# A change to a kernel

A Trainium2 kernel in Tile for eight cores. Each change is traced through the code before it is run; then its result is given, and at the end why.

## The inputs

From the reference program:

~~~python
D_MODEL = 1024
BATCH = 1
SEQ = 512
DEPTH = 1
CHUNK = 64
ATT_HEADS = 8
ATT_KV_HEADS = 2
HEAD_DIM = 64
WINDOW = 128
WIN_CHUNKS = WINDOW // CHUNK
ATT_WIDTH = ATT_HEADS * HEAD_DIM
KV_WIDTH = ATT_KV_HEADS * HEAD_DIM
SSD_INNER = D_MODEL
SSD_HEAD_DIM = 64
SSD_HEADS = SSD_INNER // SSD_HEAD_DIM
SSD_GROUPS = 2
SSD_STATE = 64
CONV_WIDTH = 4
SSD_CONV_DIM = SSD_INNER + 2 * SSD_GROUPS * SSD_STATE
DT_MIN = 0.001
DT_MAX = 0.1
N_EXPERT_GROUPS = 4
EXPERTS_PER_GROUP = 8
N_EXPERTS = N_EXPERT_GROUPS * EXPERTS_PER_GROUP
TOP_K_INNER = 2
D_FF_EXPERT = 256
PLE_DIM = 256
LN_EPS = 1e-5
RMS_EPS = 1e-5
DN_ALPHA = (2 * DEPTH) ** 0.25
DN_BETA = (8 * DEPTH) ** -0.25
NEG_INF = -1e30
IN_PROJ_DIM = ATT_WIDTH + 2 * KV_WIDTH + SSD_INNER + SSD_CONV_DIM + SSD_HEADS + 2 * D_MODEL
kernel_name = 'hybrid_swa_ssd_hmoe_deepnorm'
~~~

## The kernel

This version passes the check below. Parts that the changes do not touch are left out, as marked.

~~~python
import numpy as np
import ml_dtypes
from concourse import mybir
import concourse.bass as bass
BF = mybir.dt.bfloat16
F32 = mybir.dt.float32
AF = mybir.ActivationFunctionType
OP = mybir.AluOpType
AX = mybir.AxisListType
C8 = ("core_a", "core_b", "hbm")
GROUPS = [list(range(8))]
ALPHA = 2.0 ** 0.25
NEG = -1e30
CAP = 64
def input_shard_spec():
    exp = (None, ("core_a", "core_b"), "hbm", None, None)
    return {
# ... lines 18 to 23 left out
        "w_exp_gate": exp,
        "w_exp_up": exp,
        "w_exp_down": exp,
    }
def _consts():
    i = np.arange(128)
    ident = np.eye(128, dtype=np.float32)
# ... lines 31 to 34 left out
    maskneg = np.where(i[None, :] >= i[:, None], 0.0, NEG).astype(np.float32)
# ... lines 36 to 39 left out
    cb = np.concatenate([ident, uincl, ones, maskneg, ustrict, iota, sel.reshape(128, 256)], axis=1).astype(ml_dtypes.bfloat16)
    cf = np.concatenate([ident, np.roll(ident, 64, axis=1)], axis=1).astype(np.float32)
# ... lines 42 to 46 left out
    ab = np.stack([np.where(valid, -(2.0 ** -(h + 1)) * dist, NEG) for h in range(8)]).astype(np.float32)
    par = np.stack([np.broadcast_to(np.array([1.0 - h % 2, h % 2], np.float32), (128, 2)) for h in range(8)])
    ab = np.concatenate([ab, par], axis=2).astype(np.float32)
    return cb, cf, ab
def kernel(tc, ins, outs):
    E = mybir.EngineType
    with tc.manual_schedule(engines={E.Activation, E.PE, E.DVE, E.SP}):
        _body(tc, ins, outs)
def _body(tc, ins, outs):
    nc = tc.nc
    pid = nc.partition_id()
    grp = nc.snap(pid // 4) if hasattr(nc, "snap") else pid // 4
    cb_np, cf_np, ab_np = _consts()
    cb_d = nc.inline_tensor(cb_np, name="c_bf")
    cf_d = nc.inline_tensor(cf_np, name="c_f32")
    ab_d = nc.inline_tensor(ab_np, name="c_ab")
    wpool_cm = tc.tile_pool(name="w", bufs=1)
    pp_cm = tc.tile_pool(name="ps", bufs=8, space=bass.MemoryType.PSUM)
    with wpool_cm as W, pp_cm as PP:
        def ps(name, shape=(128, 512), dt=F32):
            return PP.tile(list(shape), dt, tag="ps", name=name)
        share = {"r2": "hT", "s3": "wp", "r3": "wa", "r4": "ws", "wed": "xx", "h2": "wg", "Pm": "MM", "PT": "LL", "xg": "sc",
                 "ysl": "rowm", "ga": "y2", "gs": "pe", "h1f": "pTs", "sg": "ho", "h1p": "dg", "sq": "qT", "yn": "kT",
                 "att": "xsT", "yw": "xdt", "s4": "sz", "pre": "thx", "s2": "thb", "h1b": "thz", "act": "Bt", "h1": "xp",
                 "pu": "Ct"}
        def sb(name, shape, dt=BF):
            return W.tile(list(shape), dt, name=name, tag="t_" + share.get(name, name))
        xx = sb("xx", [128, 2, 4, 1024])
        x, xn = xx[:, 0], xx[:, 1]
        xv = ins["x"][0].rearrange("(b p) d -> p b d", p=128)
        cb = sb("cb", [128, cb_np.shape[1]])
        cf = sb("cf", [128, cf_np.shape[1]], F32)
        va = sb("va", [16, 128])
        vr = sb("vr", [34, 128])
        cbr = sb("cbr", [1, 256])
        srow = sb("srow", [1, 8])
        sd, ad, gd = nc.sync.dma_start, nc.scalar.dma_start, nc.gpsimd.dma_start
        rowv = lambda ap, k: ap.rearrange("(k p) -> k p", k=k)
# ... lines 85 to 97 stand in the diff
        sd(out=srow[:, 2:4], in_=ins["a_log"][:, :])
        sd(out=srow[:, 4:6], in_=ins["d_skip"][:, :])
        sd(out=srow[:, 6:7], in_=ins["sinks"][:, :])
        sd(out=vr[8:10, :], in_=ins["b_gate"][0])
        sd(out=vr[10:18, :], in_=rowv(ins["ssd_norm_w"][0], 8))
        sd(out=vr[18:26, :], in_=rowv(ins["ln1_w"][0], 8))
        sd(out=vr[26:34, :], in_=rowv(ins["ln1_b"][0], 8))
        sd(out=cbr[:, 0:128], in_=cbv[bass.ds(pid * 128, 128)].unsqueeze(0))
        sd(out=cbr[:, 128:256].rearrange("o (u c) -> o u c", u=2), in_=cbv[1024:1280].rearrange("(o u g c) -> o u g c", o=1, u=2, g=2)[:, :, bass.ds(grp, 1), :].squeeze(2))
        ident, uincl, ones_b = (cb[:, 128 * j:128 * (j + 1)] for j in range(3))
        ux = cb[:, 128:640]
        maskneg, ustr = cb[:, 640:768], cb[:, 768:896]
        iota = cb[:, 896:896 + CAP]
        sel = cb[:, 896 + CAP:896 + CAP + 256].rearrange("p (b t) -> p b t", b=4)
        identf, swapf = (cf[:, 128 * j:128 * (j + 1)] for j in range(2))
        wi = ins["w_in"][0].rearrange("(k p) c -> p k c", p=128)
        wp = sb("wp", [128, 4, 8, 128])
# ... lines 115 to 124 stand in the diff
        ab = sb("ab", [128, 258], F32)
        sd(out=ab[:], in_=ab_d[bass.ds(pid, 1)].squeeze(0))
# ... lines 127 to 136 stand in the diff
            big(wg[:, j], wi[:, :, bass.ds(pid * 128 + 3088 + 1024 * j, 128)])
        wa = sb("wa", [128, 4, 1024])
        big(wa[:], ins["w_out_attn"][0].rearrange("(r p) c -> p r c", p=128))
        ws = sb("ws", [128, 8, 1024])
# ... lines 141 to 224 stand in the diff
            rows[nm] = sb("row_" + nm, [128, 512])
        for c in range(2):
            cs = slice(512 * c, 512 * c + 512)
            hs = slice(64 * c, 64 * c + 64)
            gd(out=xo[hs, :], in_=ins["x"][0][bass.ds(pid * 64, 64), cs])
            for nm in ("ln0_w", "ln0_b"):
                gd(out=rows[nm][hs, :], in_=ins[nm][cs].partition_broadcast(64))
        wrb = sb("wrb", [128, 8, 36])
        gd(out=wrb[:, :, 0:4], in_=ins["w_router_group"][0].rearrange("(k p) c -> p k c", p=128))
        gd(out=wrb[:, :, 4:36], in_=ins["w_router_expert"][0].rearrange("(k p) c -> p k c", p=128))
        rb = sb("rb", [1, 36])
        gd(out=rb[:, 0:4], in_=ins["b_router_group"][:, :])
        gd(out=rb[:, 4:36], in_=ins["b_router_expert"][:, :])
        for nm in ("ln1_w", "ln1_b", "ln2_w", "ln2_b"):
            for c in range(2):
                gd(out=rows[nm][64 * c:64 * c + 64, :], in_=ins[nm][0, 512 * c:512 * c + 512].partition_broadcast(64))
        brow = sb("brow", [1, 1024])
# ... lines 242 to 258 stand in the diff
        dtt = sb("dtt", [128, 4, 2], F32)
# ... lines 260 to 282 stand in the diff
        for c in range(3):
            for i in range(2):
                nc.tensor.matmul(pac[:, c + 1:4, :], ones_b, dAb[:, i, c:c + 1, :].to_broadcast([128, 3 - c, 2]), start=False, stop=(c == 2 and i == 1), skip_group_check=True)
        nac = sb("nac", [128, 4, 2], F32)
        nc.vector.tensor_scalar(nac[:], pac[:], -1.0, None, OP.mult)
        prow = [ps("prow0"), ps("prow1")]
        for h in range(2):
            for c in range(4):
                for i in range(2):
                    nc.tensor.matmul(prow[h][:, 128 * c:512], dAb[:, i, c, h:h + 1].to_broadcast([128, 128]), ux[:, 0:512 - 128 * c], start=(c == 0 and i == 0), stop=(c == 3 and i == 1), skip_group_check=True)
        rowm = sb("rowm", [128, 2, 4, 128], F32)
        LL = sb("LL", [128, 2, 1280])
        offs = [0, 512, 896, 1152]
        for h in range(2):
            nc.vector.tensor_tensor(rowm[:, h], prow[h][:].rearrange("p (b l) -> p b l", b=4), maskneg.unsqueeze(1).to_broadcast([128, 4, 128]), OP.add)
        def decay(h):
            for q in range(4):
                if q < 3:
# ... lines 301 to 383 stand in the diff
                nc.tensor.transpose(pT2[:, 2 * i, :], pe[:, i, 0:128], ident)
# ... lines 385 to 417 stand in the diff
            nc.tensor.transpose(ppo[:, k, :], po[:, 128 * k:128 * k + 128], ident[0:64, 0:64])
        nc.vector.tensor_copy(pob[:], ppo[:])
        wr = sb("wr", [128, 8, 36], F32)
        wrl = sb("wrl", [128, 8, 36], F32)
        nc.vector.tensor_copy(wr[:], wrb[:])
        nc.vector.tensor_tensor(wrl[:], wr[:], vf[:, 34:42].unsqueeze(2).to_broadcast([128, 8, 36]), OP.mult)
# ... lines 424 to 427 left out
        pws = ps("pws", [64, 2, 36])
        for k in range(8):
            nc.tensor.matmul(pws[:, 0, :], onef[:], wrl[:, k, :], start=(k == 0), stop=(k == 7))
        for k in range(8):
            nc.tensor.matmul(pws[:, 1, :], vf[:, 42 + k:43 + k].to_broadcast([128, 64]), wr[:, k, :], start=(k == 0), stop=False)
# ... lines 433 to 436 left out
        def pair_stats(src, mv):
            st = sb("stp%d" % len(pair_n), [128, 12], F32)
            pair_n.append(1)
            nc.vector.bn_stats(st[:, 0:6], src)
            psw = ps("psw%d" % len(pair_n), [128, 6])
            nc.tensor.matmul(psw[:], swapf, st[:, 0:6], start=True, stop=True)
            nc.vector.tensor_copy(st[:, 6:12], psw[:])
            nc.vector.bn_aggr(mv, st[:])
        mvo = sb("mvo", [128, 2], F32)
# ... lines 446 to 452 stand in the diff
        sq = sb("sq", [128, 8, 64])
        nc.scalar.activation(sq[:], r1y[:], AF.Square)
        yw = sb("yw", [128, 8, 64])
        nc.vector.tensor_tensor(yw[:], r1y[:], vf[:, 26:34].unsqueeze(2).to_broadcast([128, 8, 64]), OP.mult)
        prs = ps("prs", [128, 2, 64])
        for g in range(2):
            for r in range(4):
                nc.tensor.matmul(prs[:, g, :], ones_b, sq[:, 4 * g + r, :], start=(r == 0), stop=(r == 3))
        rsn = sb("rsn", [128, 2, 64], F32)
        rstd_act(prs[:], rsn[:], scale=1.0 / 512)
        att = sb("att", [128, 4, 64])
        rpair = r1t[:].rearrange("p (r u) f -> p r u f", u=2)
        nc.vector.tensor_tensor(att[:], rpair[:, :, 0], rpair[:, :, 1], OP.add)
        yn = sb("yn", [128, 2, 4, 64])
        nc.vector.tensor_tensor(yn[:], yw[:].rearrange("p (g r) t -> p g r t", g=2), rsn[:].unsqueeze(2).to_broadcast([128, 2, 4, 64]), OP.mult)
        pya = ps("pya", [128, 8, 64])
# ... lines 469 to 471 left out
        pys = [ps("pys%d" % u, [128, 4, 64]) for u in range(2)]
# ... lines 473 to 479 left out
        nc.vector.scalar_tensor_tensor(v3(ga), r1g[:, :, 0:64], 1.0, pya[:], OP.add, OP.mult)
        for u in range(2):
            us = slice(4 * u, 4 * u + 4)
            nc.vector.scalar_tensor_tensor(v3(gs)[:, us], r1g[:, us, 64:128], 1.0, pys[u][:], OP.add, OP.mult)
            nc.vector.tensor_tensor(pre[:, us], v3(ga)[:, us], v3(gs)[:, us], OP.add)
        h1p = sb("h1p", [128, 512], F32)
        h1c = sb("h1c", [128, 512], F32)
# ... lines 487 to 489 left out
        rs1 = sb("rs1", [128, 1], F32)
        pm = ps("pm")
        for r in range(8):
            for c in range(2):
                nc.tensor.matmul(pm[64 * c:64 * c + 64, :], pre[:, r, :], wo[:, r, 512 * c:512 * c + 512], start=(r == 0), stop=(r == 7), skip_group_check=True)
        nc.vector.scalar_tensor_tensor(h1p[:], pm[:], 0.5, ho[:], OP.mult, OP.add)
        ph = ps("ph", [128, 4, 128])
# ... lines 497 to 499 left out
        nc.scalar.activation(h1f[:], ph[:], AF.Copy)
        pair_stats(h1p[:], mv1[:])
        rstd_act(mv1[:, 1:2], rs1[:])
        nc.vector.tensor_scalar(nmu[:], mv1[:, 0:1], -1.0, None, OP.mult)
        plg = ps("plg", [64, 36])
        for k in range(8):
# ... lines 506 to 512 stand in the diff
        s2m = sb("s2m", [64, 32])
        s2w = sb("s2w", [64, 32])
        with tc.collective(replica_groups=GROUPS, shared_outs=[r2[:], r2m[:], r2w[:]], sems=4) as cc:
# ... lines 516 to 522 stand in the diff
            t1 = sb("t1", [64, 16], F32)
            nc.vector.tensor_reduce(t1[:, 0:1], lg[:, 0:4], AX.X, OP.max)
            gm = sb("gm", [64, 4], F32)
            nc.vector.tensor_scalar(gm[:], lg[:, 0:4], t1[:, 0:1], NEG, OP.is_lt, OP.mult)
            el = sb("el", [64, 4, 8], F32)
            nc.vector.tensor_tensor(el[:], lg[:, 4:36].rearrange("p (g e) -> p g e", g=4), gm[:].unsqueeze(2).to_broadcast([64, 4, 8]), OP.add)
            elf = el[:].rearrange("p g e -> p (g e)")
            m8 = sb("m8", [64, 8], F32)
# ... lines 531 to 536 stand in the diff
            eg = sb("eg", [64, 4], F32)
            ex = sb("ex", [64, 32], F32)
            nc.scalar.activation(eg[:], lg[:, 0:4], AF.Exp, bias=t1[:, 1:2], accum_out=t1[:, 2:3])
            nc.scalar.activation(ex[:], elf, AF.Exp, bias=t1[:, 3:4])
            nc.scalar.activation(t1[:, 4:5], m8[:, 1:2], AF.Exp, bias=t1[:, 3:4])
            nc.scalar.preload_act_table_set("exp_and_others")
            nc.vector.tensor_scalar(t1[:, 5:6], t1[:, 4:5], 1.0, t1[:, 2:3], OP.add, OP.mult)
            nc.vector.reciprocal(t1[:, 6:7], t1[:, 5:6])
            nc.vector.scalar_tensor_tensor(s2w[:], ex[:], t1[:, 6:7], s2m[:], OP.mult, OP.mult)
            iw = cc.remote_dma_broadcast_einops(r2w[:], s2w[:], remote_sem=cc.sems[3], **AGP)
            cc.wait_inc(cc.sems[2], im, acquire=[r2m[:]])
            cc.wait_inc(cc.sems[0], i0, acquire=[r2[:, :, 0:512]])
            cc.wait_inc(cc.sems[1], i1, acquire=[r2[:, :, 512:1024]])
            cc.wait_inc(cc.sems[3], iw, acquire=[r2w[:]])
        nc.gpsimd.tensor_scalar(h1[:], h1c[:], rs1[:], None, OP.mult)
        nc.gpsimd.tensor_tensor(h1[:], h1[:], rows["ln1_b"][:], OP.add)
        h1b = sb("h1b", [128, 4, 128])
        phb = ps("phb", [128, 4, 128], BF)
        for k in range(4):
            nc.tensor.transpose(phb[:, k, :], s2[:, 128 * k:128 * k + 128], ident)
        nc.scalar.activation(h1b[:], phb[:], AF.Copy)
        pu = sb("pu", [128, 512])
        ppl = ps("ppl")
        for k in range(2):
# ... lines 561 to 566 stand in the diff
        nc.tensor.matmul(ppos[:], ustr, mk[:], start=True, stop=False, skip_group_check=True)
        for c in range(3):
            nc.tensor.matmul(ppos[:, c + 1:4, :], ones_b, mk[:, c:c + 1, :].to_broadcast([128, 3 - c, 4]), start=False, stop=(c == 2), skip_group_check=True)
        far = sb("far", [128, 4, 4], F32)
        nc.vector.tensor_scalar(far[:], mk[:], -1.0, -8192.0, OP.add, OP.mult)
        pos = sb("pos", [128, 4, 4], F32)
        nc.vector.tensor_tensor(pos[:], ppos[:], far[:], OP.add)
# ... lines 574 to 581 left out
        sgm = sb("sgm", [128, 2, CAP], F32)
        def moe_pass(first):
            for b in range(4):
                nc.vector.tensor_tensor(Pm[:, b], iota.unsqueeze(1).to_broadcast([128, 4, CAP]), pos[:, b, :].unsqueeze(2).to_broadcast([128, 4, CAP]), OP.is_equal)
            for k in range(0, 8, 2):
                pt = ps("pgx%d" % k, [128, 2, 4 * CAP])
                for kk in range(2):
                    for b in range(4):
                        nc.tensor.matmul(pt[:, kk, :], r2[:, b, 128 * (k + kk):128 * (k + kk) + 128], Pm[:, b].rearrange("p e c -> p (e c)"), start=(b == 0), stop=(b == 3))
                if k % 4 == 0:
                    nc.scalar.activation(xg[:, k:k + 2, :], pt[:], AF.Copy)
                else:
                    nc.vector.tensor_copy(xg[:, k:k + 2, :], pt[:])
            pPT = ps("pPT", [128, 8, 128], BF)
            for i in range(2):
                for b in range(4):
                    nc.tensor.transpose(pPT[:, 4 * i + b, :], Pm[:, b, 2 * i:2 * i + 2, :].rearrange("p e c -> p (e c)"), ident)
            nc.vector.tensor_copy(PT[:].rearrange("p i b t -> p (i b) t"), pPT[:])
            if first:
                nc.vector.tensor_copy(cmh[:], r2w[:, :, bass.ds(pid * 4, 4)])
            pw = ps("pw", [128, 2, 4])
# ... lines 603 to 608 left out
            for e in range(4):
                pgu = ps("pgu%d" % e, [128, 4, CAP])
                for t, w in ((0, weg), (1, weu)):
# ... lines 612 to 614 left out
                nc.scalar.activation(sgm[:], pgu[:, 0:2, :], AF.Tanh, scale=0.5)
                nc.vector.scalar_tensor_tensor(sgm[:], sgm[:], 1.0, pgu[:, 0:2, :], OP.add, OP.mult)
                nc.vector.tensor_tensor(act[:, e], sgm[:], pgu[:, 2:4, :], OP.mult)
            for c in range(2):
                for i in range(2):
                    pd = ps("pd%d%d" % (i, c))
                    for j in range(2):
                        e = 2 * i + j
                        for f in range(2):
                            nc.tensor.matmul(pd[64 * j:64 * j + 64, :], act[:, e, f, :], wed[:, e, f, 512 * c:512 * c + 512], start=(f == 0), stop=(f == 1), skip_group_check=True)
                    if i == 0:
                        nc.scalar.activation(ysl[:, i, 512 * c:512 * c + 512], pd[:], AF.Copy, scale=wsl[:, i:i + 1])
                    else:
                        nc.vector.tensor_scalar(ysl[:, i, 512 * c:512 * c + 512], pd[:], wsl[:, i:i + 1], None, OP.mult)
            for c in range(2):
                for b in range(4):
                    po_ = ps("po%d%d" % (b, c))
# ... lines 632 to 634 left out
                    if not first:
                        nc.vector.tensor_tensor(dst, dst, po_[:], OP.add)
                    elif b % 2 == 0:
                        nc.scalar.activation(dst, po_[:], AF.Copy)
# ... lines 639 to 666 left out
        with tc.collective(replica_groups=GROUPS, shared_outs=[r3[:]], sems=2) as cc:
            incs = [cc.remote_dma_broadcast_einops(r3[:, c], s3[:, c], remote_sem=cc.sems[c], rearrange="R (S a) b f -> S (R a) b f", sizes={"a": 16}) for c in range(2)]
            for c in range(2):
                cc.wait_inc(cc.sems[c], incs[c], acquire=[r3[:, c]])
# ... lines 671 to 683 left out
        with tc.collective(replica_groups=GROUPS, shared_outs=[r4[:]], sems=2) as cc:
            incs = [cc.remote_dma_broadcast_einops(r4[:, :, 512 * c:512 * c + 512], s4[64 * c:64 * c + 64, :], remote_sem=cc.sems[c], repeat="R (a b) f -> S (R a) b f", sizes={"b": 4}) for c in range(2)]
            for c in range(2):
                cc.wait_inc(cc.sems[c], incs[c], acquire=[r4[:, :, 512 * c:512 * c + 512]])
# ... lines 688 to 690 left out
~~~

## The check

Each version is built for the chip and then run in the instruction-level simulator with its race detector on. The run must end, and the outputs must be finite and agree with the reference within bounds. A version can fail by a data race, a semaphore race, a deadlock, NaN or inf, wrong values, a read of memory that it has not written, or a refusal by the build. The simulator fills memory that was never written with NaN and refuses most reads of bytes that still belong to an earlier tile. Tile gives a tile its slot at its first write; tiles of one tag take their slots in the order in which the code first writes them, while other ready work may be reordered; a deadlock over slots is found when the kernel is built. The race detector takes semaphore waits and drains, with what follows from them, as order. Queue order serves between TensorE's matmuls and transposes, except in the row-tile case below; on another engine it does not order a compute instruction's write after an earlier compute instruction's read, whatever the distance. It also counts as data races, when nothing orders them, two engines on one PSUM bank and 32-partition quadrant, reads included; two matmuls from different row tiles of one tiling mode into one bank and quadrant; and two Pool instructions in which different Q7 cores both read or both write the same 16 partitions, the cores being counted from each operand's start partition. A wait on an engine's compute instruction covers its earlier compute instructions. Most reads of SBUF or PSUM bytes last written under another tensor's name are refused, padding included.

## Change 1, to the kernel above

~~~diff
--- before.py
+++ after.py
@@ -85,13 +85,14 @@
         cw = ins["conv_w"][0]
         cbv = ins["conv_b"][0]
         ad(out=x[:, 0, :], in_=xv[:, 0, :])
+        sd(out=cb[:, 0:128], in_=cb_d[:, 0:128])
         sd(out=x[:, 1, :], in_=xv[:, 1, :])
         ad(out=x[:, 2, :], in_=xv[:, 2, :])
+        sd(out=va[0:8, :], in_=rowv(ins["ln0_w"][:], 8))
+        sd(out=va[8:16, :], in_=rowv(ins["ln0_b"][:], 8))
         sd(out=x[:, 3, :], in_=xv[:, 3, :])
         nc.scalar.preload_act_table_set("natural_log_exp_and_others")
-        sd(out=cb[:, 0:768], in_=cb_d[:, 0:768])
-        sd(out=va[0:8, :], in_=rowv(ins["ln0_w"][:], 8))
-        sd(out=va[8:16, :], in_=rowv(ins["ln0_b"][:], 8))
+        sd(out=cb[:, 128:768], in_=cb_d[:, 128:768])
         sd(out=vr[0:4, :], in_=cw[:, bass.ds(pid * 128, 128)])
         sd(out=vr[4:8, :].rearrange("j (u c) -> j u c", u=2), in_=cw[:, 1024:1280].rearrange("j (u g c) -> j u g c", u=2, g=2)[:, :, bass.ds(grp, 1), :].squeeze(2))
         sd(out=srow[:, 0:2], in_=ins["dt_bias"][:, :])
@@ -115,10 +116,10 @@
         wx, wbc, wqk, wz = (wp[:, j] for j in range(4))
         wvd = sb("wvd", [128, 8, 66])
         wg = sb("wg", [128, 2, 8, 128])
+        gd(out=wqk[:, :, 0:64], in_=wi[:, :, bass.ds(pid * 64, 64)])
+        gd(out=wqk[:, :, 64:128], in_=wi[:, :, bass.ds(grp * 64 + 512, 64)])
         gd(out=wvd[:, :, 64:66], in_=wi[:, :, bass.ds(pid * 2 + 3072, 2)])
         gd(out=wvd[:, :, 0:64], in_=wi[:, :, bass.ds(grp * 64 + 640, 64)])
-        gd(out=wqk[:, :, 0:64], in_=wi[:, :, bass.ds(pid * 64, 64)])
-        gd(out=wqk[:, :, 64:128], in_=wi[:, :, bass.ds(grp * 64 + 512, 64)])
         gd(out=wx, in_=wi[:, :, bass.ds(pid * 128 + 1792, 128)])
         for u in range(2):
             gd(out=wbc[:, :, 64 * u:64 * u + 64], in_=wi[:, :, bass.ds(grp * 64 + 2816 + 128 * u, 64)])
@@ -127,10 +128,10 @@
         sd(out=cf[:], in_=cf_d[:, :])
         sd(out=cb[:, 768:], in_=cb_d[:, 768:])
         flight = []
-        def big(out, in_):
+        def big(out, in_, depth=3, after=None):
             i = nc.sync.dma_start(out=out, in_=in_)
-            if len(flight) >= 3:
-                tc.add_manual_dep(i.ins, flight[-3].ins.name, mybir.DependencyInfo(mybir.DependencyClass.Sync, mybir.DependencyReason.DATA), reason="bounded prefetch")
+            for j in ([flight[-depth]] if len(flight) >= depth else []) + ([after] if after is not None else []):
+                tc.add_manual_dep(i.ins, j.ins.name, mybir.DependencyInfo(mybir.DependencyClass.Sync, mybir.DependencyReason.DATA), reason="bounded prefetch")
             flight.append(i)
         big(wz, wi[:, :, bass.ds(pid * 128 + 768, 128)])
         for j in range(2):
@@ -141,84 +142,6 @@
         wsv = ins["w_out_ssd"][0].rearrange("(r p) c -> p r c", p=128)
         for j in range(4):
             big(ws[:, 2 * j:2 * j + 2], wsv[:, 2 * j:2 * j + 2])
-        wo = sb("wo", [128, 8, 1024])
-        wov = ins["w_out"][0].rearrange("(r p) c -> p r c", p=128)
-        for j in range(4):
-            big(wo[:, 2 * j:2 * j + 2], wov[:, 2 * j:2 * j + 2])
-        wpl = sb("wpl", [128, 2, 1024])
-        big(wpl[:], ins["w_ple"][0].rearrange("(k p) c -> p k c", p=128))
-        weg = sb("weg", [128, 4, 8, 256])
-        weu = sb("weu", [128, 4, 8, 256])
-        for e in range(4):
-            big(weg[:, e], ins["w_exp_gate"][0, 0, e].rearrange("(k p) f -> p k f", p=128))
-            big(weu[:, e], ins["w_exp_up"][0, 0, e].rearrange("(k p) f -> p k f", p=128))
-        wpg = sb("wpg", [128, 8, 1024])
-        cn = sb("cn", [128, 8], F32)
-        nc.vector.memset(cn[:, 0:1], 1e-5)
-        one5 = sb("one5", [1, 512])
-        nc.vector.memset(one5[:], 1.0)
-        def rstd_act(var_ap, out_ap, scale=1.0):
-            nc.scalar.activation(out_ap, var_ap, AF.Ln, scale=scale, bias=cn[0:out_ap.shape[0], 0:1])
-            nc.scalar.activation(out_ap, out_ap, AF.Exp, scale=-0.5)
-        st0 = sb("st0", [128, 4, 2, 6], F32)
-        mv0 = sb("mv0", [128, 4, 2], F32)
-        rs0 = sb("rs0", [128, 4], F32)
-        sa0 = sb("sa0", [128, 2], F32)
-        hT = sb("hT", [128, 8, 512])
-        pT = [ps("pT%d" % u, [128, 2, 512], BF) for u in range(4)]
-        def stats0(b):
-            for c in range(2):
-                nc.vector.bn_stats(st0[:, b, c, :], x[:, b, 512 * c:512 * c + 512])
-            nc.vector.bn_aggr(mv0[:, b, :], st0[:, b].rearrange("p a c -> p (a c)"))
-        def norm0(b):
-            nc.vector.tensor_scalar(xn[:, b, :], x[:, b, :], mv0[:, b, 0:1], rs0[:, b:b + 1], OP.subtract, OP.mult)
-            for k in range(8):
-                nc.tensor.transpose(pT[k // 2][:, k % 2, 128 * b:128 * b + 128], xn[:, b, 128 * k:128 * k + 128], ident)
-        vf = sb("vf", [128, 56], F32)
-        pva = ps("pva", [128, 16], BF)
-        stats0(0)
-        rstd_act(mv0[:, 0, 1:2], rs0[:, 0:1])
-        nc.scalar.activation(xn[:, 2, :], x[:, 2, :], AF.Identity, accum_out=sa0[:, 0:1])
-        stats0(1)
-        rstd_act(mv0[:, 1, 1:2], rs0[:, 1:2])
-        nc.scalar.activation(xn[:, 2, :], x[:, 2, :], AF.Square, accum_out=sa0[:, 1:2])
-        norm0(0)
-        nc.tensor.transpose(pva[:], va[:], ident[0:16, 0:16])
-        norm0(1)
-        stats0(3)
-        nc.vector.tensor_copy(vf[:, 0:16], pva[:])
-        rstd_act(mv0[:, 3, 1:2], rs0[:, 3:4])
-        nc.vector.tensor_scalar(mv0[:, 2, :], sa0[:], 1.0 / 1024, None, OP.mult)
-        nc.vector.scalar_tensor_tensor(sa0[:, 0:1], mv0[:, 2, 0:1], mv0[:, 2, 0:1], mv0[:, 2, 1:2], OP.mult, OP.subtract)
-        nc.vector.tensor_scalar(mv0[:, 2, 1:2], sa0[:, 0:1], -1.0, 0.0, OP.mult, OP.max)
-        rstd_act(mv0[:, 2, 1:2], rs0[:, 2:3])
-        norm0(3)
-        norm0(2)
-        for k in range(8):
-            src = pT[k // 2][:, k % 2, :]
-            if k % 2 == 0:
-                nc.scalar.activation(hT[:, k, :], src, AF.Identity, scale=vf[:, k:k + 1], bias=vf[:, 8 + k:9 + k])
-            else:
-                nc.vector.tensor_scalar(hT[:, k, :], src, vf[:, k:k + 1], vf[:, 8 + k:9 + k], OP.mult, OP.add)
-        pvr = ps("pvr", [128, 34], BF)
-        nc.tensor.transpose(pvr[:], vr[:], ident[0:34, 0:34])
-        nc.vector.tensor_copy(vf[:, 16:50], pvr[:])
-        psr = ps("psr", [128, 7])
-        nc.tensor.matmul(psr[:], ones_b[0:1, :], srow[:, 0:7], start=True, stop=True)
-        sv = sb("sv", [128, 8], F32)
-        nc.vector.tensor_copy(sv[:, 0:2], psr[:, 0:2])
-        nc.scalar.activation(sv[:, 2:4], psr[:, 2:4], AF.Exp)
-        for h in range(2):
-            nc.vector.tensor_scalar(sv[64 * h:64 * h + 64, 4:5], psr[64 * h:64 * h + 64, 4 + h:5 + h], 0.25, None, OP.mult)
-        nc.vector.tensor_copy(sv[:, 6:7], psr[:, 6:7])
-        hbg = sb("hbg", [128, 2], F32)
-        nc.vector.tensor_scalar(hbg[:], vf[:, 24:26], 0.5, None, OP.mult)
-        dg = sb("dg", [128, 2, 4, 128])
-        for c in range(2):
-            for j in range(4):
-                nc.gpsimd.tensor_scalar(dg[:, c, j, :], ident, vf[:, 16 + 4 * c + j:17 + 4 * c + j], None, OP.mult)
-        sc = sb("sc", [128, 4, 256], F32)
-        nc.gpsimd.memset(sc[:, 0, 0:128], NEG)
         xo = sb("xo", [128, 512])
         rows = {}
         for nm in ("ln0_w", "ln0_b", "ln1_w", "ln1_b", "ln2_w", "ln2_b"):
@@ -242,17 +165,112 @@
         gd(out=brow[:], in_=ins["b_ple_gate"][0:1, :])
         po = sb("po", [64, 256])
         gd(out=po[:], in_=ins["p"][0, 0])
-        def proj(name, w):
-            pt = ps(name)
-            for k in range(8):
-                nc.tensor.matmul(pt[:], w[:, k, :], hT[:, k, :], start=(k == 0), stop=(k == 7))
-            return pt
+        cn = sb("cn", [128, 8], F32)
+        nc.vector.memset(cn[:, 0:1], 1e-5)
+        nc.vector.memset(cn[:, 1:2], -0.5)
+        one5 = sb("one5", [128, 512])
+        nc.vector.memset(one5[:], 1.0)
         xp = sb("xp", [128, 2, 516])
         nc.vector.memset(xp[:, :, 0:3], 0.0)
+        def warm(name, n):
+            pw_ = ps("warm" + name)
+            for _ in range(n):
+                nc.tensor.matmul(pw_[:], one5[:, 0:128], one5[:], start=True, stop=True)
+        def rstd_act(var_ap, out_ap, scale=1.0):
+            nc.scalar.activation(out_ap, var_ap, AF.Ln, scale=scale, bias=cn[0:out_ap.shape[0], 0:1])
+            nc.scalar.activation(out_ap, out_ap, AF.Exp, scale=-0.5)
+        st0 = sb("st0", [128, 4, 2, 6], F32)
+        mv0 = sb("mv0", [128, 4, 2], F32)
+        lv0 = sb("lv0", [128, 4], F32)
+        rs0 = sb("rs0", [128, 4], F32)
+        sa0 = sb("sa0", [128, 2], F32)
+        ms0 = sb("ms0", [128, 2, 4])
+        rsb = sb("rsb", [128, 2, 4])
+        hT = sb("hT", [128, 8, 512])
+        vf = sb("vf", [128, 56], F32)
+        wbT = sb("wbT", [128, 2, 8])
+        def stats0(b):
+            for c in range(2):
+                nc.vector.bn_stats(st0[:, b, c, :], x[:, b, 512 * c:512 * c + 512])
+            nc.vector.bn_aggr(mv0[:, b, :], st0[:, b].rearrange("p a c -> p (a c)"))
+        warm("0", 5)
+        pT = [ps("pT%d" % u, [128, 2, 512], BF) for u in range(4)]
+        def trans0(b):
+            for k in range(8):
+                nc.tensor.transpose(pT[k // 2][:, k % 2, 128 * b:128 * b + 128], x[:, b, 128 * k:128 * k + 128], ident)
+        def evac0(k):
+            src = pT[k // 2][:, k % 2, :]
+            if k in (0, 3, 6):
+                nc.scalar.activation(hT[:, k, :], src, AF.Copy, scale=vf[:, k:k + 1])
+            else:
+                nc.vector.tensor_scalar(hT[:, k, :], src, vf[:, k:k + 1], None, OP.mult)
+        pva = ps("pva", [128, 50], BF)
+        nc.scalar.activation(xn[:, 2, :], x[:, 2, :], AF.Identity, accum_out=sa0[:, 0:1])
+        nc.scalar.activation(xn[:, 2, :], x[:, 2, :], AF.Square, accum_out=sa0[:, 1:2])
+        trans0(0)
+        trans0(2)
+        trans0(1)
+        nc.tensor.transpose(pva[:, 0:16], va[:], ident[0:16, 0:16])
+        trans0(3)
+        stats0(0)
+        stats0(1)
+        nc.vector.tensor_copy(vf[:, 0:16], pva[:, 0:16])
+        nc.vector.tensor_copy(wbT[:].rearrange("p a k -> p (a k)"), pva[:, 0:16])
+        stats0(3)
+        nc.vector.tensor_scalar(mv0[:, 2, :], sa0[:], 1.0 / 1024, None, OP.mult)
+        nc.vector.scalar_tensor_tensor(sa0[:, 0:1], mv0[:, 2, 0:1], mv0[:, 2, 0:1], mv0[:, 2, 1:2], OP.mult, OP.subtract)
+        nc.vector.tensor_scalar(mv0[:, 2, 1:2], sa0[:, 0:1], -1.0, 0.0, OP.mult, OP.max)
+        evac0(0)
+        evac0(1)
+        nc.scalar.activation(lv0[:], mv0[:, :, 1], AF.Ln, bias=cn[:, 0:1])
+        nc.scalar.activation(rs0[:], lv0[:], AF.Exp, scale=-0.5)
+        nc.scalar.activation(ms0[:, 1, :], lv0[:], AF.Exp, scale=0.5)
+        evac0(2)
+        evac0(3)
+        nc.vector.tensor_scalar(ms0[:, 0, :], mv0[:, :, 0], -1.0, None, OP.mult)
+        nc.vector.tensor_copy(rsb[:, 0], rs0[:])
+        nc.vector.tensor_tensor(rsb[:, 1], rs0[:], rsb[:, 0], OP.subtract)
+        for k in range(4, 8):
+            evac0(k)
+        pcs = ps("pcs", [2, 322])
+        csum = sb("csum", [2, 6, 128])
+        def colsum(pt, o, w, n):
+            for k in range(8):
+                nc.tensor.matmul(pt[:, o:o + n], wbT[:, :, k], w[:, k, :], start=(k == 0), stop=(k == 7))
+        colsum(pcs, 0, wqk, 128)
+        pqk = ps("pqk")
+        for k in range(8):
+            nc.tensor.matmul(pqk[:], wqk[:, k, :], hT[:, k, :], start=(k == 0), stop=False)
+        pms = ps("pms", [2, 512])
+        for b in range(4):
+            nc.tensor.matmul(pms[:, 128 * b:128 * b + 128], ms0[:, :, b], ident, start=True, stop=True)
+        msr = sb("msr", [2, 512])
+        nc.scalar.activation(msr[:], pms[:], AF.Copy)
+        colsum(pcs, 256, wvd, 66)
+        colsum(pcs, 128, wx, 128)
+        csvd = sb("csvd", [2, 66])
+        nc.vector.tensor_copy(csum[:, 0, :], pcs[:, 0:128])
+        nc.vector.tensor_copy(csvd[:], pcs[:, 256:322])
+        nc.vector.tensor_copy(csum[:, 1, :], pcs[:, 128:256])
+        prb = ps("prb")
+        for b in range(4):
+            for i in range(2):
+                nc.tensor.matmul(prb[:, 128 * b:128 * b + 128], rsb[:, i, b:b + 1].to_broadcast([128, 128]), ident, start=(i == 0), stop=(i == 1))
+        rsB = sb("rsB", [128, 512], F32)
+        nc.scalar.activation(rsB[:], prb[:], AF.Copy)
         pvd = ps("pvd", [128, 4, 66])
         for b in range(4):
             for k in range(8):
-                nc.tensor.matmul(pvd[:, b, :], hT[:, k, 128 * b:128 * b + 128], wvd[:, k, :], start=(k == 0), stop=(k == 7))
+                nc.tensor.matmul(pvd[:, b, :], hT[:, k, 128 * b:128 * b + 128], wvd[:, k, :], start=(k == 0), stop=False)
+            nc.tensor.matmul(pvd[:, b, :], msr[:, 128 * b:128 * b + 128], csvd[:], start=False, stop=True)
+        nc.tensor.matmul(pqk[:], csum[:, 0, :], msr[:], start=False, stop=True)
+        nc.tensor.transpose(pva[:, 16:50], vr[:], ident[0:34, 0:34])
+        nc.vector.tensor_copy(vf[:, 16:50], pva[:, 16:50])
+        psr = ps("psr", [128, 7])
+        nc.tensor.matmul(psr[:], ones_b[0:1, :], srow[:, 0:7], start=True, stop=True)
+        sv = sb("sv", [128, 8], F32)
+        nc.vector.tensor_copy(sv[:, 0:2], psr[:, 0:2])
+        nc.scalar.activation(sv[:, 2:4], psr[:, 2:4], AF.Exp)
         d1 = sb("d1", [128, 4, 2], F32)
         d2 = sb("d2", [128, 4, 2], F32)
         d3 = sb("d3", [128, 4, 2], F32)
@@ -260,23 +278,48 @@
         dts = sb("dts", [128, 4, 2], F32)
         dA = sb("dA", [128, 4, 2], F32)
         dAb = sb("dAb", [128, 2, 4, 2])
-        nc.vector.tensor_tensor(d1[:], pvd[:, :, 64:66], sv[:, 0:2].unsqueeze(1).to_broadcast([128, 4, 2]), OP.add)
+        nc.vector.tensor_tensor(d1[:], pvd[:, :, 64:66], rs0[:].unsqueeze(2).to_broadcast([128, 4, 2]), OP.mult)
+        nc.vector.tensor_tensor(d1[:], d1[:], sv[:, 0:2].unsqueeze(1).to_broadcast([128, 4, 2]), OP.add)
         nc.scalar.activation(d2[:], d1[:], AF.Abs)
         nc.scalar.activation(d3[:], d2[:], AF.Exp, scale=-1.0)
         nc.scalar.activation(d2[:], d3[:], AF.Ln, bias=1.0)
         nc.scalar.preload_act_table_set("exp_and_others")
+        qT = sb("qT", [64, 512])
+        kT = sb("kT", [64, 512])
+        nc.scalar.activation(qT[:], pqk[0:64, :], AF.Copy)
+        nc.vector.tensor_tensor(kT[:], pqk[64:128, :], rsB[64:128, :], OP.mult)
         nc.vector.scalar_tensor_tensor(dtt[:], d1[:], 0.0, d2[:], OP.max, OP.add)
         nc.vector.scalar_tensor_tensor(dA[:], dtt[:], -1.0, sv[:, 2:4].unsqueeze(1).to_broadcast([128, 4, 2]), OP.mult, OP.mult)
         nc.vector.tensor_copy(dAb[:, 0], dA[:])
         nc.vector.tensor_tensor(dAb[:, 1], dA[:], dAb[:, 0], OP.subtract)
+        def proj(name, w, j):
+            pt = ps(name)
+            for k in range(8):
+                nc.tensor.matmul(pt[:], w[:, k, :], hT[:, k, :], start=(k == 0), stop=False)
+            nc.tensor.matmul(pt[:], csum[:, j, :], msr[:], start=False, stop=True)
+            return pt
+        px = proj("px", wx, 1)
+        nc.vector.tensor_tensor(xp[:, 0, 3:515], px[:], rsB[:], OP.mult)
+        v = sb("v", [128, 4, 2, 64])
+        rsp = sb("rsp", [128, 2, 4], F32)
+        for u in range(2):
+            nc.vector.tensor_scalar(rsp[:, u], rs0[:], ab[:, 256 + u:257 + u], None, OP.mult)
+        for u in range(2):
+            nc.vector.tensor_tensor(v[:, :, u, :], pvd[:, :, 0:64], rsp[:, u].unsqueeze(2).to_broadcast([128, 4, 64]), OP.mult)
+        rs8 = sb("rs8", [128, 4], F32)
+        nc.vector.tensor_scalar(rs8[:], rs0[:], 0.125, None, OP.mult)
+        for h in range(2):
+            nc.vector.tensor_scalar(sv[64 * h:64 * h + 64, 4:5], psr[64 * h:64 * h + 64, 4 + h:5 + h], 0.25, None, OP.mult)
+        nc.vector.tensor_copy(sv[:, 6:7], psr[:, 6:7])
+        hbg = sb("hbg", [128, 2], F32)
+        nc.vector.tensor_scalar(hbg[:], vf[:, 24:26], 0.5, None, OP.mult)
         nc.vector.tensor_scalar(dts[:], dtt[:], 0.0625, None, OP.mult)
-        pqk = proj("pqk", wqk)
-        qT = sb("qT", [64, 512])
-        kT = sb("kT", [64, 512])
-        nc.vector.tensor_copy(qT[:], pqk[0:64, :])
-        nc.scalar.activation(kT[:], pqk[64:128, :], AF.Copy)
-        px = proj("px", wx)
-        nc.scalar.activation(xp[:, 0, 3:515], px[:], AF.Copy)
+        dg = sb("dg", [128, 2, 4, 128])
+        for c in range(2):
+            for j in range(4):
+                nc.gpsimd.tensor_scalar(dg[:, c, j, :], ident, vf[:, 16 + 4 * c + j:17 + 4 * c + j], None, OP.mult)
+        sc = sb("sc", [128, 4, 256], F32)
+        nc.gpsimd.memset(sc[:, 0, 0:128], NEG)
         pac = ps("pac", [128, 4, 2])
         for i in range(2):
             nc.tensor.matmul(pac[:], uincl, dAb[:, i], start=(i == 0), stop=False, skip_group_check=True)
@@ -301,83 +344,80 @@
                     nc.scalar.activation(LL[:, h, offs[q] + 128:offs[q] + 512 - 128 * q], prow[h][:, 128 * (q + 1):512], AF.Exp, bias=nac[:, q, h:h + 1])
                 nc.scalar.activation(LL[:, h, offs[q]:offs[q] + 128], rowm[:, h, q, :], AF.Exp, bias=nac[:, q, h:h + 1])
         decay(0)
-        pbc = proj("pbc", wbc)
-        nc.vector.tensor_copy(xp[:, 1, 3:515], pbc[:])
-        v = sb("v", [128, 4, 2, 64])
-        for u in range(2):
-            nc.vector.tensor_scalar(v[:, :, u, :], pvd[:, :, 0:64], ab[:, 256 + u:257 + u], None, OP.mult)
+        pcs2 = ps("pcs2", [2, 512])
+        colsum(pcs2, 0, wbc, 128)
+        nc.vector.tensor_copy(csum[:, 2, :], pcs2[:, 0:128])
+        pbc = proj("pbc", wbc, 2)
+        nc.vector.tensor_tensor(xp[:, 1, 3:515], pbc[:], rsB[:], OP.mult)
         psc = [ps("psc0", [128, 2, 256]), ps("psc1", [128, 2, 256])]
         for i in range(4):
             k0 = max(0, 128 * (i - 1))
             c0 = 128 if i == 0 else 0
             nc.tensor.matmul(psc[i // 2][:, i % 2, c0:256], qT[:, 128 * i:128 * i + 128], kT[:, k0:128 * (i + 1)], start=True, stop=True)
-        nc.vector.scalar_tensor_tensor(sc[:, 0, 128:256], psc[0][:, 0, 128:256], 0.125, ab[:, 128:256], OP.mult, OP.add)
-        nc.vector.scalar_tensor_tensor(sc[:, 1, :], psc[0][:, 1, :], 0.125, ab[:, 0:256], OP.mult, OP.add)
-        nc.vector.scalar_tensor_tensor(sc[:, 2:4, :], psc[1][:], 0.125, ab[:, 0:256].unsqueeze(1).to_broadcast([128, 2, 256]), OP.mult, OP.add)
+        for i in range(4):
+            c0 = 128 if i == 0 else 0
+            nc.vector.scalar_tensor_tensor(sc[:, i, c0:256], psc[i // 2][:, i % 2, c0:256], rs8[:, i:i + 1], ab[:, c0:256], OP.mult, OP.add)
+        def conv(name, c):
+            pt = ps(name)
+            for j in range(4):
+                nc.tensor.matmul(pt[:], dg[:, c, j, :], xp[:, c, j:j + 512], start=(j == 0), stop=False)
+            nc.tensor.matmul(pt[:], cbr[:, 128 * c:128 * c + 128], one5[0:1, :], start=False, stop=True)
+            return pt
+        pcx = conv("pcx", 0)
+        pcb = conv("pcb", 1)
+        xsT = sb("xsT", [128, 512])
+        thx = sb("thx", [128, 512])
+        Bt = sb("Bt", [64, 512])
+        Ct = sb("Ct", [64, 512])
+        thb = sb("thb", [128, 512])
+        nc.scalar.activation(thb[:], pcb[:], AF.Tanh, scale=0.5)
+        nc.vector.scalar_tensor_tensor(Bt[:], thb[0:64, :], 1.0, pcb[0:64, :], OP.add, OP.mult)
+        nc.vector.scalar_tensor_tensor(Ct[:], thb[64:128, :], 1.0, pcb[64:128, :], OP.add, OP.mult)
+        nc.scalar.activation(thx[:], pcx[:], AF.Tanh, scale=0.5)
+        decay(1)
         mx = sb("mx", [128, 4], F32)
         nmx = sb("nmx", [128, 4], F32)
         es = sb("es", [128, 4], F32)
         sm = sb("sm", [128, 4], F32)
         nc.vector.tensor_reduce(mx[:], sc[:], AX.X, OP.max)
         nc.vector.tensor_scalar(nmx[:], mx[:], sv[:, 6:7], -1.0, OP.max, OP.mult)
-        def conv(name, c):
-            pt = ps(name)
-            for j in range(4):
-                nc.tensor.matmul(pt[:], dg[:, c, j, :], xp[:, c, j:j + 512], start=(j == 0), stop=False)
-            nc.tensor.matmul(pt[:], cbr[:, 128 * c:128 * c + 128], one5[:], start=False, stop=True)
-            return pt
-        pcx = conv("pcx", 0)
-        xsT = sb("xsT", [128, 512])
-        thx = sb("thx", [128, 512])
-        nc.scalar.activation(thx[:], pcx[:], AF.Tanh, scale=0.5)
         nc.vector.scalar_tensor_tensor(xsT[:], thx[:], 1.0, pcx[:], OP.add, OP.mult)
-        decay(1)
-        pcb = conv("pcb", 1)
-        Bt = sb("Bt", [64, 512])
-        Ct = sb("Ct", [64, 512])
-        thb = sb("thb", [128, 512])
-        nc.scalar.activation(thb[:], pcb[:], AF.Tanh, scale=0.5)
-        nc.vector.scalar_tensor_tensor(Bt[:], thb[0:64, :], 1.0, pcb[0:64, :], OP.add, OP.mult)
-        nc.vector.scalar_tensor_tensor(Ct[:], thb[64:128, :], 1.0, pcb[64:128, :], OP.add, OP.mult)
+        for j, w in ((3, wz), (4, wg[:, 0]), (5, wg[:, 1])):
+            colsum(pcs2, 128 * (j - 2), w, 128)
+        nc.scalar.activation(es[:], nmx[:], AF.Exp, bias=sv[:, 6:7])
+        pe = sb("pe", [128, 4, 256])
+        for i in range(4):
+            nc.scalar.activation(pe[:, i, :], sc[:, i, :], AF.Exp, bias=nmx[:, i:i + 1], accum_out=sm[:, i:i + 1])
+        pg = [ps("pg0"), ps("pg1"), ps("pg2", [128, 256])]
+        gap = [pg[0][:], pg[1][:, 0:384], pg[2][:], pg[1][:, 384:512]]
+        for q in range(4):
+            nc.tensor.matmul(gap[q], Bt[:, 128 * q:128 * q + 128], Ct[:, 128 * q:512], start=True, stop=True)
+        nc.vector.tensor_copy(csum[:, 3:6, :].rearrange("p a c -> p (a c)"), pcs2[:, 128:512])
         pxs = ps("pxs", [128, 4, 128], BF)
         for b in range(4):
             nc.tensor.transpose(pxs[:, b, :], xsT[:, 128 * b:128 * b + 128], ident)
         xdt = sb("xdt", [128, 4, 2, 64])
         nc.vector.tensor_tensor(xdt[:], pxs[:].rearrange("p b (h e) -> p b h e", h=2), dts[:].unsqueeze(3).to_broadcast([128, 4, 2, 64]), OP.mult)
-        nc.scalar.activation(es[:], nmx[:], AF.Exp, bias=sv[:, 6:7])
-        pe = sb("pe", [128, 4, 256])
-        for i in range(4):
-            nc.scalar.activation(pe[:, i, :], sc[:, i, :], AF.Exp, bias=nmx[:, i:i + 1], accum_out=sm[:, i:i + 1])
-        pz = proj("pz", wz)
-        sz = sb("sz", [128, 512])
-        thz = sb("thz", [128, 512])
-        nc.scalar.activation(thz[:], pz[:], AF.Tanh, scale=0.5)
-        pg = [ps("pg0"), ps("pg1"), ps("pg2", [128, 256])]
-        gap = [pg[0][:], pg[1][:, 0:384], pg[2][:], pg[1][:, 384:512]]
-        for q in range(4):
-            nc.tensor.matmul(gap[q], Bt[:, 128 * q:128 * q + 128], Ct[:, 128 * q:512], start=True, stop=True)
+        pz = proj("pz", wz, 3)
         MM = sb("MM", [128, 2, 1280])
         for q in range(4):
             n = 512 - 128 * q
             nc.vector.tensor_tensor(MM[:, :, offs[q]:offs[q] + n], gap[q].unsqueeze(1).to_broadcast([128, 2, n]), LL[:, :, offs[q]:offs[q] + n], OP.mult)
+        sz = sb("sz", [128, 512])
+        zs = sb("zs", [128, 512])
+        thz = sb("thz", [128, 512])
+        nc.vector.tensor_tensor(zs[:], pz[:], rsB[:], OP.mult)
+        nc.scalar.activation(thz[:], zs[:], AF.Tanh, scale=0.5)
         nc.vector.tensor_tensor(sm[:], sm[:], es[:], OP.add)
         nc.vector.reciprocal(es[:], sm[:])
         for i in range(4):
             nc.vector.tensor_scalar(pe[:, i, :], pe[:, i, :], es[:, i:i + 1], None, OP.mult)
-        nc.vector.scalar_tensor_tensor(sz[:], thz[:], 1.0, pz[:], OP.add, OP.mult)
-        s1g = sb("s1g", [128, 8, 128])
-        s1t = sb("s1t", [128, 8, 64])
-        s1y = sb("s1y", [128, 8, 64])
-        r1g = sb("r1g", [128, 8, 128])
-        r1t = sb("r1t", [128, 8, 64])
-        r1y = sb("r1y", [128, 8, 64])
-        def gate(j):
-            pgt = ps("pgt%d" % j)
-            for k in range(8):
-                nc.tensor.matmul(pgt[:], wg[:, j, k, :], hT[:, k, :], start=(k == 0), stop=(k == 7))
-            nc.scalar.activation(s1g[:, :, 64 * j:64 * j + 64], pgt[:].rearrange("p (s t) -> p s t", s=8), AF.Tanh, scale=0.5, bias=hbg[:, j:j + 1])
-        gate(0)
-        gate(1)
+        nc.vector.scalar_tensor_tensor(sz[:], thz[:], 1.0, zs[:], OP.add, OP.mult)
+        py = ps("py")
+        for q in range(4):
+            n = 512 - 128 * q
+            for h in range(2):
+                nc.tensor.matmul(py[64 * h:64 * h + 64, 128 * q:512], xdt[:, q, h, :], MM[:, h, offs[q]:offs[q] + n], start=(q == 0), stop=(q == 3), skip_group_check=True)
         pT2 = ps("pT2", [128, 8, 128], BF)
         for i in range(4):
             if i > 0:
@@ -385,33 +425,55 @@
             nc.tensor.transpose(pT2[:, 2 * i + 1, :], pe[:, i, 128:256], ident)
         pTs = sb("pTs", [128, 8, 128])
         nc.scalar.activation(pTs[:, 1:8, :], pT2[:, 1:8, :], AF.Copy)
-        py = ps("py")
-        for q in range(4):
-            n = 512 - 128 * q
-            for h in range(2):
-                nc.tensor.matmul(py[64 * h:64 * h + 64, 128 * q:512], xdt[:, q, h, :], MM[:, h, offs[q]:offs[q] + n], start=(q == 0), stop=(q == 3), skip_group_check=True)
+        s1g = sb("s1g", [128, 8, 128])
+        s1t = sb("s1t", [128, 8, 64])
+        s1y = sb("s1y", [128, 8, 64])
+        r1g = sb("r1g", [128, 8, 128])
+        r1t = sb("r1t", [128, 8, 64])
+        r1y = sb("r1y", [128, 8, 64])
+        y2 = sb("y2", [128, 512], F32)
+        nc.vector.scalar_tensor_tensor(y2[:], xsT[:], sv[:, 4:5], py[:], OP.mult, OP.add)
+        nc.vector.tensor_tensor(s1y[:], y2[:].rearrange("p (s t) -> p s t", s=8), sz[:].rearrange("p (s t) -> p s t", s=8), OP.mult)
         pat = ps("pat")
         for i in range(4):
             if i > 0:
                 nc.tensor.matmul(pat[:, 128 * i:128 * i + 128], v[:, i - 1].rearrange("p u d -> p (u d)"), pTs[:, 2 * i, :], start=True, stop=False)
             nc.tensor.matmul(pat[:, 128 * i:128 * i + 128], v[:, i].rearrange("p u d -> p (u d)"), pTs[:, 2 * i + 1, :], start=(i == 0), stop=True)
-        y2 = sb("y2", [128, 512], F32)
-        nc.vector.scalar_tensor_tensor(y2[:], xsT[:], sv[:, 4:5], py[:], OP.mult, OP.add)
-        nc.vector.tensor_tensor(s1y[:], y2[:].rearrange("p (s t) -> p s t", s=8), sz[:].rearrange("p (s t) -> p s t", s=8), OP.mult)
         nc.scalar.activation(s1t[:], pat[:].rearrange("p (s t) -> p s t", s=8), AF.Copy)
+        gsc = sb("gsc", [128, 512])
+        def gate(j):
+            pgt = proj("pgt%d" % j, wg[:, j], 4 + j)
+            nc.vector.tensor_tensor(gsc[:], pgt[:], rsB[:], OP.mult)
+            nc.scalar.activation(s1g[:, :, 64 * j:64 * j + 64], gsc[:].rearrange("p (s t) -> p s t", s=8), AF.Tanh, scale=0.5, bias=hbg[:, j:j + 1])
+        gate(0)
+        gate(1)
         nc.scalar.preload_act_table_set("natural_log_exp_and_others")
         with tc.collective(replica_groups=GROUPS, shared_outs=[r1g[:], r1t[:], r1y[:]], sems=3) as cc:
             e1 = []
-            for n, (d_, s_) in enumerate(((r1g, s1g), (r1y, s1y), (r1t, s1t))):
+            for n, (d_, s_) in enumerate(((r1y, s1y), (r1t, s1t), (r1g, s1g))):
                 e1.append(cc.remote_dma_broadcast_einops(d_[:], s_[:], remote_sem=cc.sems[n], rearrange="R p S f -> S p R f"))
-            for n, d_ in ((1, r1y), (2, r1t), (0, r1g)):
+                if n == 1:
+                    e1_trig = cc.last_trigger
+            for n, d_ in ((0, r1y), (1, r1t), (2, r1g)):
                 cc.wait_inc(cc.sems[n], e1[n], acquire=[d_[:]])
+        wo = sb("wo", [128, 8, 1024])
+        wov = ins["w_out"][0].rearrange("(r p) c -> p r c", p=128)
+        for j in range(4):
+            big(wo[:, 2 * j:2 * j + 2], wov[:, 2 * j:2 * j + 2], after=e1_trig if j == 0 else None)
+        wpl = sb("wpl", [128, 2, 1024])
+        big(wpl[:], ins["w_ple"][0].rearrange("(k p) c -> p k c", p=128), 2)
+        weg = sb("weg", [128, 4, 8, 256])
+        weu = sb("weu", [128, 4, 8, 256])
+        for e in range(4):
+            big(weg[:, e], ins["w_exp_gate"][0, 0, e].rearrange("(k p) f -> p k f", p=128), 2)
+            big(weu[:, e], ins["w_exp_up"][0, 0, e].rearrange("(k p) f -> p k f", p=128), 2)
         wed = sb("wed", [128, 4, 2, 1024])
         for e in range(4):
-            big(wed[:, e], ins["w_exp_down"][0, 0, e].rearrange("(k p) d -> p k d", p=128))
+            big(wed[:, e], ins["w_exp_down"][0, 0, e].rearrange("(k p) d -> p k d", p=128), 2)
+        wpg = sb("wpg", [128, 8, 1024])
         wpv = ins["w_ple_gate"][0].rearrange("(k p) c -> p k c", p=128)
         for j in range(4):
-            big(wpg[:, 2 * j:2 * j + 2], wpv[:, 2 * j:2 * j + 2])
+            big(wpg[:, 2 * j:2 * j + 2], wpv[:, 2 * j:2 * j + 2], 2)
         pob = sb("pob", [128, 2, 64])
         ppo = ps("ppo", [128, 2, 64], BF)
         for k in range(2):
@@ -446,7 +508,8 @@
         rso = sb("rso", [128, 1], F32)
         ho = sb("ho", [128, 512], F32)
         pair_stats(xo[:], mvo[:])
-        rstd_act(mvo[:, 1:2], rso[:])
+        nc.gpsimd.tensor_scalar(rso[:], mvo[:, 1:2], 1e-5, None, OP.add)
+        nc.gpsimd.tensor_tensor(rso[:], rso[:], cn[:, 1:2], OP.pow)
         nc.vector.scalar_tensor_tensor(ho[:], xo[:], mvo[:, 0:1], rows["ln0_w"][:], OP.subtract, OP.mult)
         nc.vector.scalar_tensor_tensor(ho[:], ho[:], rso[:], rows["ln0_b"][:], OP.mult, OP.add)
         nc.gpsimd.tensor_scalar(ho[:], ho[:], ALPHA, None, OP.mult)
@@ -506,7 +569,6 @@
             nc.tensor.matmul(plg[:], h1f[:, k % 4, 64 * (k // 4):64 * (k // 4) + 64], wrl[:, k, :], start=(k == 0), stop=(k == 7))
         nc.vector.scalar_tensor_tensor(h1c[:], h1p[:], mv1[:, 0:1], rows["ln1_w"][:], OP.subtract, OP.mult)
         s2 = sb("s2", [128, 512])
-        nc.vector.scalar_tensor_tensor(s2[:], h1c[:], rs1[:], rows["ln1_b"][:], OP.mult, OP.add)
         r2 = sb("r2", [128, 4, 1024])
         r2m = sb("r2m", [128, 4, 32])
         r2w = sb("r2w", [128, 4, 32])
@@ -516,7 +578,6 @@
             AGP = dict(repeat="R (a b) f -> S (R a) b f", sizes={"b": 4})
             def send_h(c):
                 return cc.remote_dma_broadcast_einops(r2[:, :, 512 * c:512 * c + 512], s2[64 * c:64 * c + 64, :], remote_sem=cc.sems[c], **AGP)
-            i0 = send_h(0)
             lg = sb("lg", [64, 36], F32)
             nc.vector.scalar_tensor_tensor(lg[:], wsum[:, 0, :], nmu[0:64, :], plg[:], OP.mult, OP.add)
             nc.vector.scalar_tensor_tensor(lg[:], lg[:], rs1[0:64, :], wsum[:, 1, :], OP.mult, OP.add)
@@ -531,6 +592,8 @@
             nc.vector.max(m8[:], elf)
             nc.vector.tensor_scalar(s2m[:], elf, m8[:, 1:2], None, OP.is_ge)
             im = cc.remote_dma_broadcast_einops(r2m[:], s2m[:], remote_sem=cc.sems[2], **AGP)
+            nc.vector.scalar_tensor_tensor(s2[:], h1c[:], rs1[:], rows["ln1_b"][:], OP.mult, OP.add)
+            i0 = send_h(0)
             i1 = send_h(1)
             nc.vector.tensor_scalar(t1[:, 1:2], t1[:, 0:1], -1.0, None, OP.mult)
             nc.vector.tensor_scalar(t1[:, 3:4], m8[:, 0:1], -1.0, None, OP.mult)
@@ -561,6 +624,7 @@
             for c in range(2):
                 nc.tensor.matmul(ppl[64 * c:64 * c + 64, :], pob[:, k, :], wpl[:, k, 512 * c:512 * c + 512], start=(k == 0), stop=(k == 1), skip_group_check=True)
         nc.vector.tensor_scalar(pu[:], ppl[:], 0.5, None, OP.mult)
+        warm("2", 8)
         mk = sb("mk", [128, 4, 4])
         nc.vector.tensor_copy(mk[:], r2m[:, :, bass.ds(pid * 4, 4)])
         ppos = ps("ppos", [128, 4, 4])
~~~

### Trace

1. The diff, in order.
   - `cb[:, 0:768]` is loaded as `0:128` and `128:768`; the va loads move earlier, and so do the wqk loads on the Pool queue.
   - `big` gains `depth` and `after`.
   - wo, wpl, weg, weu and wpg loads move behind the first collective; xo, rows and wrb loads move earlier.
   - `one5` becomes [128, 512] and `cn` gets column 1.
   - LN0 is no longer applied before projection: raw x is transposed into pT0..3, and msr, csum, rsB correct it afterwards.
   - pcs, pms, prb, pcs2 and warm tiles join PSUM tag "ps" (8 slots). New SBUF: lv0, ms0, rsb, wbT, csum, csvd, msr, rsB, rsp, rs8, zs, gsc.
   - Attention, conv, gate and SSD work is reordered. Collective 1 sends r1y, r1t, r1g on sems 0, 1, 2.
   - rso comes from Pool `pow`; s2 is computed after the mask send; `warm("2", 8)` is added.

2. Constant loads. `0:128`, `128:768` and `768:` cover all 1216 columns. The first transpose reads only ident (0:128). `ones_b` (256:384) lies in the second part.

3. `warm("0", 5)` reads `one5[:, 0:128]` and `one5[:]`. Does anything fill partitions 1 to 127? `memset(one5[:], 1.0)` covers the whole [128, 512] tile before it. The output is 512 fp32, one bank, and nobody reads it. conv uses `one5[0:1, :]` against cbr [1, 128], so K is 1 on both sides.

4. Algebra. hT holds x·w0. `wbT` copies 16 values as [2, 8]: row 0 ln0_w, row 1 ln0_b. `colsum` therefore gives rows Σw0·W and Σb0·W. ms0 row 0 is −mean, row 1 is `Exp(0.5·lv0)`, the standard deviation. The K=2 matmul adds −mean·Σw0W + std·Σb0W; multiplying by rs gives the LN0 projection. For b=2, `mv0[:, 2, :]` is mean and E[x²], then max(E[x²]−mean², 0), before the Ln.

5. Is every consumer scaled exactly once? px, pbc, pz, pgt: times rsB (token on the free axis). pvd has tokens on partitions: dt uses `rs0[b]`, v uses `rsp[u, b]`. q is unscaled, k takes rsB, and sc takes `rs8[:, i]`, 0.125·rs of query block i. Each is scaled once. rsB is `rsb[:, i, b]` broadcast against ident with a high and a low half, so out[m, n] = rs[n] close to fp32. For sc, i=0 uses c0=128 with ab[:, 128:256]; i=1, i=2 and i=3 use all 256. The Pool memset covers `sc[:, 0, 0:128]`.

6. Indices. csum slots: 0 wqk, 1 wx, 2 wbc; j=3, 4, 5 write pcs2 at 128, 256, 384, and `csum[:, 3:6]` copies 128:512. `gate(j)` reads 4 and 5, pz reads 3. csvd is 256:322, 66 wide. All match.

7. PSUM groups. In pcs the groups 0:128, 256:322 and 128:256 run one after another, each closed. The Trainium skill's PSUM page says `first_mm` clears the bank's bits but not its data, so finished columns survive. pqk stays open while pcs, pms, prb and pvd get starts. Could one clear pqk's bits? pqk is a live tile with its own bank, and its closing `start=False, stop=True` meets set bits. In pvd each b closes with its K=2 matmul before b+1 starts. pva holds two bf16 transposes, 0:16 and 16:50: even counts, 4-byte aligned starts, so no half-word is spilled.

8. Row tiles. A K=2 matmul joins K=128 matmuls in pqk and px. The stated conflict is between different row tiles of one tiling mode; both start at row 0 here and queue order applies.

9. Engine pairs on one bank. evac0(0) on ACT and evac0(1) on DVE both read pT0; likewise 2/3 on pT1 and 6/7 on pT3. The dependency tracking over tiles orders same-bank accesses of two engines. No trip has one engine needed earlier and queued later: ACT runs 0, Ln, Exp, Exp, 3, 6; DVE runs 1, 2, 4, 5, 7.

10. PSUM slots on the fixed PE order. warm0, pT0-3, pva, pcs, pqk use eight. pms is the ninth: warm0 has only PE writers and is released. prb: pT0-3 are free, since pqk's matmuls need all of hT. Middle: prow0, prow1, pcs2, pbc, psc0, psc1, pcx, pcb are eight at most; px and pac were read by DVE earlier, and psr's last reads precede nac. Before pg0 the psc tiles drain through sc. At pz: pcs2, pcx, pcb, pg0-2, pxs, pz is eight even if nothing has drained of these; prow1 needs decay(1), which follows thx and waits on nothing after it. py needs MM, hence the pg tiles are read. No wait for a slot points forward.

11. Cross-engine cycles. pvd's last matmul waits for csvd (DVE) and msr (ACT); csvd waits for colsum(wvd), earlier on PE. pbc's last waits for csum[2], which follows rowm, which needs prow, earlier on PE. pcb waits for xp[:, 1]. decay(0) precedes thb on ACT. csum[3:6] precedes xdt and MM on DVE, and its colsums precede pg on PE. No loop.

12. `big(..., after=e1_trig)`: the first wo load waits for the trigger of n=1 (r1t). Does that trigger need anything later on SP? s1t needs pat, v, pTs; their weights are loaded earlier. So there is no cycle. That `cc.last_trigger` exists with `.ins` is not shown; nothing printed contradicts it. With depth 2 the index is `flight[-2]`, always earlier.

13. Semaphores. `e1[0..2]` pair with sems 0, 1, 2, and the waits use (0, r1y), (1, r1t), (2, r1g). In collective 2, im, i0, i1, iw keep sems 2, 0, 1, 3. s2 is written in full before i0 and i1. One send per semaphore in each.

14. Shared tags. wed takes xx's slot: x's last readers are the transposes and stats, which precede. r2 takes hT's, after gate(1). s2 takes thb's, whose last read is Ct. h1p takes dg's, after conv. wpg is untagged elsewhere.

15. Operands. kT: PSUM pqk[64:128] and SBUF rsB[64:128], one PSUM input. `rso`: Pool reads mvo and cn[:, 1:2], all SBUF fp32; −0.5 is memset. Whether Pool takes `pow` in tensor_tensor, the Trainium skill does not say. gsc is reused for j=1; tile history orders its write after ACT's read.

16. Space. New: rsB 2048, gsc 1024, zs 1024, msr 1024, csum 1536, csvd 132 and small tiles, about 7 KiB. one5 costs no more, since a one-partition tile already reserved its bytes. Large tensors printed come near 190 KiB of about 208, but hidden lines prevent a total.

17. Forecast. No fault is found on the printed lines. The riskiest new access is the pqk group held open across other starts, closed by its own bank and the final `matmul(pqk[:], csum[:, 0, :], msr[:], start=False, stop=True)`. Residual doubt lies with Pool `pow`, `last_trigger` and space.

Verdict before the run: it passes the check (chance of passing: 80 in 100).

### Result

The version was refused by the build.

~~~text
ValueError: Not enough space for pool "w" with 210.53125 kb per partition, max_allocated=0 in MemoryType.SB. There was 207.8740234375 kb per partition left
Pool allocated at kernel.py:75
~~~

## Trying a fix

The build reports that pool "w" needs 210.53125 kb per partition and 207.8740234375 kb are left, which is 2721 bytes too many. The pool has bufs=1, and `sb` gives every name absent from `share` its own slot. Change 1 adds `rsB` (2048 bytes), `csum` (1536), `msr`, `zs` and `gsc` (1024 each), `csvd` and six small tiles: 7008 bytes when padded to 32. Widening `one5` adds nothing. A repair must free at least 2721 bytes without shortening a live tile. `rsB` dies after `gate(1)`, before `h1c`, equally 2048 bytes, is first written. `kT` dies after the `psc` matmuls, before `gsc`, and `yn` follows both. Sharing those slots saves 3072 bytes and leaves the change's order and arithmetic as they are.

~~~diff
--- before.py
+++ after.py
@@ -69,5 +69,5 @@
                  "ysl": "rowm", "ga": "y2", "gs": "pe", "h1f": "pTs", "sg": "ho", "h1p": "dg", "sq": "qT", "yn": "kT",
                  "att": "xsT", "yw": "xdt", "s4": "sz", "pre": "thx", "s2": "thb", "h1b": "thz", "act": "Bt", "h1": "xp",
-                 "pu": "Ct"}
+                 "pu": "Ct", "h1c": "rsB", "gsc": "kT"}
         def sb(name, shape, dt=BF):
             return W.tile(list(shape), dt, name=name, tag="t_" + share.get(name, name))
~~~

The total falls from 215584 to 212512 bytes, against about 212863 available, so the pool should fit with 351 to spare. Both slot waits point backwards: `gsc` waits for the `psc` matmuls, `yn` for the gate activations, and `h1c` for the last `rsB` multiply. The new tiles are written in full before any read. The remaining risk is a second fault that the space error hid, such as Pool `pow`, `last_trigger` or a race. Chance of passing: 80 in 100.

The patched version passed the check.

The run confirms that the two slots freed are enough and that no fault was hidden behind the space error; the patched version was not run on a chip. The patch cures the fault and keeps the whole change. It leaves only about 351 bytes; `zs` on `qT`'s slot looks like a further saving, untested. "Both slot waits" should read three: `gsc`, `yn` and `h1c`.

## Why change 1 failed

The rule comes from the pool: with `bufs=1` each tag holds one slot, sized to its biggest tile, for the whole kernel, even after that tile's last read. In this kernel, which uses no `offset=`, only a shared tag reuses those bytes. Before the change the same count gives about 208576 bytes, so roughly 4.2 KiB of spare room protected these lines.

On a chip. The build refuses this version, so no program exists and nothing reaches a chip.

The trace in hindsight. Step 16 went wrong. It found the growth correctly, "about 7 KiB", but set it on "Large tensors printed come near 190 KiB" and closed with "hidden lines prevent a total". Hidden declarations of further tags can only raise a total, so a floor was enough.

The printed declarations of the old kernel, one per tag, already come to about 207500 bytes (near 203 KiB). `xx`, `ws`, `wo`, `weg`, `weu` and `wpg` take 16384 each. `wp`, `wa` and `hT` take 8192 each, the six `s1*`/`r1*` tiles together another 8192, and `rows` takes 6144. Adding the new tiles gives about 214500, above the roughly 208 KiB (212992 bytes) that the Trainium skill's SBUF page gives as usable. As a figure for all the printed tiles, 190 KiB was some 13 KiB low even before the new tiles are added.

Step 17 then listed space last, behind `pow` and `last_trigger`. The patched version keeps both lines and passes, so neither was a fault.

Step 1 also has a slip that did not affect the verdict. The `wpg` loads already stood behind the first collective in the old code. The change moves only the `wpg` declaration there and gives its loads depth 2.

To carry over. When a change adds tags to a `bufs=1` pool that is nearly full, add up the slots in bytes, one per tag at its largest tile. If some declarations are not printed, the printed ones still give a floor, and a floor above the limit decides the case.
